# A change to a kernel

A Trainium2 kernel in Tile. Each change is traced through the code before it is run; then its result is given, and at the end why.

## The inputs

From the reference program:

~~~python
D_MODEL = 1024
BATCH = 1
SEQ = 1024
DEPTH = 1
CHUNK = 64
EPS = 1e-6
D_FF = 2816
S5_WIDTH = D_MODEL
S5_GROUP = 16
S5_GROUPS = S5_WIDTH // S5_GROUP
S5_STATE = 64
D_INNER = 2 * D_MODEL
SSD_HEADDIM = 64
SSD_HEADS = D_INNER // SSD_HEADDIM
SSD_GROUPS = 8
SSD_HPG = SSD_HEADS // SSD_GROUPS
SSD_STATE = 128
CONV_K = 4
CONV_DIM = D_INNER + 2 * SSD_GROUPS * SSD_STATE
N_BRANCH = 2
IN_SPLITS = (S5_WIDTH, D_INNER, CONV_DIM, SSD_HEADS, N_BRANCH * D_MODEL)
D_IN = S5_WIDTH + D_INNER + CONV_DIM + SSD_HEADS + N_BRANCH * D_MODEL
kernel_name = "hybrid_s5_ssd_gated_macaron"
~~~

The reference program's inputs, by name, type and shape:

~~~text
x: float32 [1, 1024, 1024]
ffn1_norm: float32 [1, 1024]
ffn1_w_gate: float32 [1, 1024, 2816]
ffn1_w_up: float32 [1, 1024, 2816]
ffn1_w_down: float32 [1, 2816, 1024]
mix_norm: float32 [1, 1024]
w_in: float32 [1, 1024, 9248]
conv_w: float32 [1, 4, 4096]
conv_b: float32 [1, 4096]
s5_A_re: float32 [1, 64, 64]
s5_A_im: float32 [1, 64, 64]
s5_log_dt: float32 [1, 64]
s5_B_re: float32 [1, 64, 64, 16]
s5_B_im: float32 [1, 64, 64, 16]
s5_C_re: float32 [1, 64, 16, 64]
s5_C_im: float32 [1, 64, 16, 64]
s5_D: float32 [1, 1024]
s5_w_glu: float32 [1, 1024, 1024]
s5_b_glu: float32 [1, 1024]
ssd_A_log: float32 [1, 32]
ssd_dt_bias: float32 [1, 32]
ssd_D: float32 [1, 32]
ssd_norm: float32 [1, 2048]
w_proj_s5: float32 [1, 1024, 1024]
w_proj_ssd: float32 [1, 2048, 1024]
b_gate: float32 [1, 2048]
w_out: float32 [1, 1024, 1024]
ffn2_norm: float32 [1, 1024]
ffn2_w_gate: float32 [1, 1024, 2816]
ffn2_w_up: float32 [1, 1024, 2816]
ffn2_w_down: float32 [1, 2816, 1024]
final_norm: float32 [1024]
~~~

## The kernel

This version passes the check below. Parts that the changes do not touch are left out, as marked.

~~~python
from contextlib import ExitStack
import concourse.bass as bass
import concourse.tile as tile
from concourse import mybir
F32 = mybir.dt.float32
F32R = mybir.dt.float32r
I32 = mybir.dt.int32
AF = mybir.ActivationFunctionType
ALU = mybir.AluOpType
PSUM = bass.MemoryType.PSUM
DRAM = bass.MemoryType.DRAM
D = 1024
L = 1024
KT = 8
NH = 2
TW = 512
DFF = 2816
NF = DFF // 128
EPS = 1e-6
NG = 8
NCH = 8
NCONST, NCP = 528, 272
# ... lines 23 to 30 left out
U0, Z0, XS0, B0, C0, G0 = 0, 8, 24, 40, 48, 56
# ... lines 32 to 36 left out
class Block:
    def __init__(self, tc, I, ctx):
        self.tc, self.nc, self.I, self.ctx = tc, tc.nc, I, ctx
        nc = self.nc
        pool = lambda name, bufs, **kw: ctx.enter_context(tc.tile_pool(name=name, bufs=bufs, reuse_waits="tile", **kw))
        self.cp = pool("cp", 1)
        self.wp = pool("wp", 2)
        self.hp = pool("hp", 16)
        self.psA = pool("psA", 5, space=PSUM)
        self.psB = pool("psB", 3, space=PSUM)
        self.nname = 0
        cp = self.cp
        self.consts = cp.tile([128, NCP], F32, name="consts")
        nc.scalar.dma_start(out=self.consts, in_=I["consts"][:, 0:NCP])
        self.ident = self.consts[:, 0:128]
        self.tri = self.consts[:, 128:256]
        self.mask16 = self.consts[:, 256:272]
        self.ones = cp.tile([128, 128], F32, name="ones")
        nc.gpsimd.memset(self.ones, 1.0)
        self.gains = cp.tile([128, 4 * KT], F32, name="gains")
        nc.scalar.dma_start(out=self.gains, in_=I["gains"])
        self.bgate = cp.tile([128, 16], F32, name="bgate")
        nc.scalar.dma_start(out=self.bgate, in_=I["bgate"])
        self.bglu = cp.tile([128, 8], F32, name="bglu")
        nc.scalar.dma_start(out=self.bglu, in_=I["bglu"])
        for b in (self.bgate, self.bglu):
            nc.vector.tensor_scalar(out=b, in0=b, scalar1=0.5, scalar2=None, op0=ALU.mult)
        self.magic = cp.tile([128, 4], I32, name="magic")
        nc.gpsimd.memset(self.magic, 0x5F3759DF)
    def nm(self, s):
        self.nname += 1
        return f"{s}_{self.nname}"
    def pool(self, name, bufs, **kw):
# ... lines 70 to 82 stand in the diff
        t.matmul(ps, lhsT=whi, rhs=xlo, start=False, stop=False)
        t.matmul(ps, lhsT=wlo, rhs=xhi, start=False, stop=last)
    def split(self, src, pool, tag, bufs=None):
        nc = self.nc
        kw = dict(bufs=bufs) if bufs else {}
        hi = pool.tile([128, TW], F32R, name=self.nm(tag + "h"), tag=tag + "h", **kw)
        nc.scalar.copy(hi, src)
        lo = pool.tile([128, TW], F32R, name=self.nm(tag + "l"), tag=tag + "l", **kw)
        nc.vector.tensor_tensor(out=lo, in0=src, in1=hi.bitcast(F32), op=ALU.subtract)
        return hi, lo
    def rstd_bcast(self, ssum, n, rb=None):
        nc, p = self.nc, self.np_
        pst = self.psB.tile([128, 4], F32, name=self.nm("pst"), tag="b")
        for t in range(4):
            nc.tensor.matmul(pst[:, t:t + 1], lhsT=ssum[:, t * 128:(t + 1) * 128], rhs=self.ones[:, 0:1],
                             start=True, stop=True)
        v = p.tile([128, 4], F32, name=self.nm("v"), tag="nv", bufs=2)
        nc.vector.tensor_scalar(out=v, in0=pst, scalar1=1.0 / n, scalar2=EPS, op0=ALU.mult, op1=ALU.add)
        yi = p.tile([128, 4], I32, name=self.nm("yi"), tag="nyi", bufs=2)
        nc.vector.tensor_scalar(out=yi, in0=v.bitcast(I32), scalar1=1, scalar2=None, op0=ALU.logical_shift_right)
        nc.vector.tensor_tensor(out=yi, in0=self.magic, in1=yi, op=ALU.subtract)
        y = yi.bitcast(F32)
        t1 = p.tile([128, 4], F32, name=self.nm("nt"), tag="nt", bufs=2)
        nv = p.tile([128, 4], F32, name=self.nm("nhv"), tag="nhv", bufs=2)
        nc.vector.tensor_scalar(out=nv, in0=v, scalar1=-0.5, scalar2=None, op0=ALU.mult)
        for _ in range(4):
            nc.vector.tensor_tensor(out=t1, in0=y, in1=y, op=ALU.mult)
            nc.vector.tensor_tensor(out=t1, in0=t1, in1=nv, op=ALU.mult)
            nc.vector.scalar_tensor_tensor(out=y, in0=t1, scalar=1.5, in1=y, op0=ALU.add, op1=ALU.mult)
        dg = p.tile([128, TW], F32, name=self.nm("dg"), tag="ndg", bufs=1)
        for t in range(4):
            nc.gpsimd.tensor_scalar(out=dg[:, t * 128:(t + 1) * 128], in0=self.ident, scalar1=y[:, t:t + 1],
                                    scalar2=None, op0=ALU.mult)
        psr = self.psB.tile([128, TW], F32, name=self.nm("psr"), tag="b")
        nc.tensor.matmul(psr, lhsT=self.ones, rhs=dg, start=True, stop=True)
        if rb is None:
            rb = p.tile([128, TW], F32, name=self.nm("rb"), tag="nrb", bufs=2)
        nc.scalar.copy(rb, psr)
        return rb
    def sumsq(self, tiles):
        nc, p = self.nc, self.np_
        ss = p.tile([128, TW], F32, name=self.nm("ss"), tag="nss", bufs=2)
        for i, x in enumerate(tiles):
            if i == 0:
                nc.scalar.activation(ss, x, AF.Square)
# ... lines 128 to 187 stand in the diff
        kw = dict(op1=op1) if op1 is not None else {}
        (eng or self.nc.vector).tensor_scalar(out=out, in0=x, scalar1=s1, scalar2=s2, op0=op0, **kw)
    def tt(self, out, a, b, op, eng=None):
# ... lines 191 to 202 stand in the diff
        self.stt(t, k, -LN2HI, t, M, A)
        self.stt(t, k, -LN2LO, t, M, A)
        self.ts(q, t, 1.0 / 5040, M)
        for c in (1 / 720, 1 / 120, 1 / 24, 1 / 6, 0.5, 1.0):
            self.stt(q, q, c, t, A, M)
        self.ts(t, k, 0.5, M, MAGIC, A)
        self.ts(t, t, MAGIC, S)
        self.tt(k, k, t, S)
        self.ts(bi, t, 127.0, A, 8388608.0, M)
        self.stt(q, q, 1.0, bi.bitcast(F32), A, M)
        self.ts(bi, k, 127.0, A, 8388608.0, M)
        self.tt(out, q, bi.bitcast(F32), M)
    def mix_consts(self, cp):
        nc, I = self.nc, self.I
        self.convw = cp.tile([128, 160], F32, name="convw")
        nc.scalar.dma_start(out=self.convw, in_=I["convw"])
        self.ssdn = cp.tile([128, 16], F32, name="ssdn")
        nc.scalar.dma_start(out=self.ssdn, in_=I["ssdn"])
# ... lines 221 to 267 stand in the diff
        self.stt(q, q, 2.0, e, A, M)
        self.stt(v, v, 0.0, q, ALU.max, A)
        self.dth = cp.tile([128, n], F32, name="dth")
        self.ts(self.dth, v, 0.5, M)
        self.tt(r3(v), r3(v), bc(aneg, NCH, 1), M)
        pc = self.psB.tile([128, TW], F32, name=self.nm("pc"), tag="b")
        nc.tensor.matmul(pc[:, 0:n], lhsT=self.tri, rhs=v, start=True, stop=True)
        nc.tensor.matmul(pc[:, n:2 * n], lhsT=self.ones, rhs=v, start=True, stop=True)
        pd = self.psB.tile([128, TW], F32, name=self.nm("pcd"), tag="b")
        nc.tensor.matmul(pd[:, 0:n], lhsT=suf, rhs=v, start=True, stop=True)
# ... lines 278 to 305 stand in the diff
            res = []
            for hf, ps in enumerate(self.lin(w, h)):
                xp = sp.tile([128, TW + 3], F32, name=self.nm("xp"), tag="xp", bufs=2)
                if hf == 0:
# ... lines 310 to 316 stand in the diff
                for i in range(3):
                    self.stt(v, xp[:, i:i + TW], cw[i], v, M, A)
                th = sp.tile([128, TW], F32, name=self.nm("th"), tag="th", bufs=2)
                nc.scalar.activation(th, v, AF.Tanh, scale=0.5)
                self.stt(v, th, 1.0, v, A, M)
                res.append(v)
            out[key] = res
        return out
    def ssd_scan(self, g, xb, sp):
        nc, pe = self.nc, self.nc.tensor
        M, A, S = ALU.mult, ALU.add, ALU.subtract
        st = None
        for c in range(NCH):
            hf, o = c // 4, (c % 4) * 128
            sl = slice(o, o + 128)
            x0, x1, Bt, Ct = (xb[k][hf] for k in ("x0", "x1", "B", "C"))
            col = slice(c * 32 + 4 * g, c * 32 + 4 * g + 4)
            h4 = lambda a: a.rearrange("p (h i) -> p h i", h=4)
            e = sp.tile([128, 512], F32, name=self.nm("e"), tag="e", bufs=3)
            nc.scalar.dma_start(out=e, in_=self.acD[c * NG + g:c * NG + g + 1, :].to_broadcast([128, 512]))
            for hh in range(4):
                cc = c * 32 + 4 * g + hh
                self.ts(e[:, hh * 128:(hh + 1) * 128], e[:, hh * 128:(hh + 1) * 128], self.acum[:, cc:cc + 1], S,
# ... lines 340 to 352 left out
            for hh in range(4):
                q = slice(hh * 64, (hh + 1) * 64)
                pe.matmul(Y[:, q], lhsT=e[:, hh * 128:(hh + 1) * 128], rhs=xdt[:, q], start=True, stop=True)
# ... lines 356 to 358 left out
            if c < NCH - 1:
                bt = sp.tile([128, 128], F32, name=self.nm("bt"), tag="bt", bufs=2)
                nc.scalar.activation(bt, T[:, 256:384], AF.Copy, scale=0.5)
                xw = sp.tile([128, 256], F32, name=self.nm("xw"), tag="xw", bufs=2)
                self.tt(h4(xw), h4(xdt), bc(self.de[:, col], 64, 2), M, eng=nc.gpsimd)
                pe.matmul(Z[:, 0:256], lhsT=bt, rhs=xw, start=True, stop=True)
                new = sp.tile([128, 256], F32, name=self.nm("st"), tag="st", bufs=2)
                if c == 0:
                    nc.scalar.copy(new, Z[:, 0:256])
                else:
                    self.tt(h4(new), h4(st), bc(self.dec[:, col], 64, 2), M, eng=nc.gpsimd)
                    self.tt(new, Z[:, 0:256], new, A)
            y = sp.tile([128, 256], F32, name=self.nm("y"), tag="y", bufs=2)
            if c:
                self.tt(h4(y), h4(Y[:, 256:512]), bc(self.ea[:, col], 64, 2), M)
                self.tt(y, Y[:, 0:256], y, A)
            else:
                nc.scalar.copy(y, Y[:, 0:256])
            for i, xt in enumerate((x0, x1)):
                pe.transpose(Z[:, 256 + i * 128:384 + i * 128], y[:, i * 128:(i + 1) * 128], self.ident)
                self.stt(xt[:, sl], xt[:, sl], self.dhead[:, 2 * g + i:2 * g + i + 1],
# ... lines 380 to 437 stand in the diff
        n = 1
        for v in shape[1:]:
            n *= v
        names = "abc"[:len(shape) - 1]
        def tmp():
            t = p.tile([128, n], F32, name=self.nm(tag), tag=tag, bufs=3)
            if len(names) == 1:
                return t
            pat = "p (" + " ".join(names) + ") -> p " + " ".join(names)
            return t.rearrange(pat, **{c: v for c, v in zip(names, shape[1:])})
        t1, t2, t3 = tmp(), tmp(), tmp()
        self.tt(t1, ai, bi, M, eng)
        self.tt(t2, ar, br, M, eng)
        self.tt(t3, ar, bi, M, eng)
        t4 = tmp()
        self.tt(outr, t2, t1, S, eng)
        self.tt(t4, ai, br, M, eng)
        if neg:
            self.ts(t4, t4, -1.0, M, eng=eng)
            self.tt(outi, t4, t3, S, eng)
        else:
            self.tt(outi, t3, t4, A, eng)
    def s5_params(self, p, p2):
        nc, I, pe = self.nc, self.I, self.nc.tensor
        M, A, S = ALU.mult, ALU.add, ALU.subtract
        G = nc.gpsimd
        col = lambda nme: p.tile([128, 32], F32, name=nme)
        par = p.tile([128, 96], F32, name="s5par")
# ... lines 466 to 474 stand in the diff
        self.stt(r, k, -PI2A, th, M, A)
        self.stt(r, k, -PI2B, r, M, A)
        self.stt(r, k, -PI2C, r, M, A)
        self.ts(r, r, 0.5, M)
        r2, sn, cs = col("s5r2"), col("s5sn"), col("s5cs")
        self.tt(r2, r, r, M)
        self.ts(sn, r2, -1.0 / 39916800, M)
        for c in (1.0 / 362880, -1.0 / 5040, 1.0 / 120, -1.0 / 6):
            self.stt(sn, sn, c, r2, A, M)
        self.stt(sn, sn, 1.0, r, A, M)
        self.ts(cs, r2, 1.0 / 479001600, M)
        for c in (-1.0 / 3628800, 1.0 / 40320, -1.0 / 720, 1.0 / 24, -0.5):
            self.stt(cs, cs, c, r2, A, M)
        self.ts(cs, cs, 1.0, A)
        co, si = col("s5co"), col("s5si")
        self.stt(si, sn, 2.0, cs, M, M)
        self.tt(co, sn, sn, M)
        self.ts(co, co, -2.0, M, 1.0, A)
# ... lines 493 to 496 left out
        self.tt(pwr[:, :, 1], mag, co, M)
        self.tt(pwi[:, :, 1], mag, si, M)
# ... lines 499 to 531 left out
        for _ in range(3):
# ... lines 533 to 545 left out
        for ft in range(8):
# ... lines 547 to 586 left out
    def s5_load(self, ft, p):
        nc = self.nc
        win = p.tile([128, 2, 512], F32, name=self.nm("win"), tag="win", bufs=1)
        nc.scalar.dma_start(out=win, in_=self.winD[ft])
        K = p.tile([128, 8, 128], F32, name=self.nm("K"), tag="K", bufs=1)
        src = self.kD[ft].rearrange("(g m) c -> m g c", m=16)
        for j in range(8):
            nc.scalar.dma_start(out=K[16 * j:16 * j + 16], in_=src[:, :, 128 - 16 * j:256 - 16 * j])
        wo = self.wo[ft % 2]
        for g2 in range(2):
            nc.scalar.dma_start(out=wo[64 * g2:64 * g2 + 64, :, :, 128 * g2:128 * g2 + 128],
                                in_=self.woD[ft, 64 * g2:64 * g2 + 64])
        E = p.tile([128, 2, 512], F32, name=self.nm("E"), tag="E", bufs=1)
        nc.scalar.dma_start(out=E, in_=self.eD[ft])
        return win, K, wo, E
    def s5_consts(self, p):
        nc = self.nc
        self.wo = []
        for i in range(2):
            w = p.tile([128, 2, 4, 256], F32, name=f"wo{i}")
            nc.gpsimd.memset(w, 0.0)
            self.wo.append(w)
        self.mask01 = p.tile([128, 128], F32, name="mask01")
        nc.gpsimd.memset(self.mask01, 1.0)
        nc.gpsimd.memset(self.mask01[:, 0:1], 0.0)
        self.m8 = p.tile([128, 32], F32, name="m8")
        nc.scalar.dma_start(out=self.m8, in_=self.m8D)
    def s5_u(self, ft, h, p):
# ... lines 615 to 621 stand in the diff
        M, A, S = ALU.mult, ALU.add, ALU.subtract
        win, K, wo, E = recs
        us = uT.rearrange("p (c j) -> p j c", j=8)
        uc = p.tile([128, L], F32, name=self.nm("uc"), tag="uc", bufs=1)
        for b in range(2):
            ps = self.psB.tile([128, TW], F32, name=self.nm("pu"), tag="b")
            for j in range(4):
                pe.transpose(ps[:, j * 128:(j + 1) * 128], us[:, 4 * b + j, :], self.ident)
            nc.scalar.copy(uc.rearrange("c (g j m) -> c j g m", g=8, j=8)[:, 4 * b:4 * b + 4],
                           ps.rearrange("c (j g m) -> c j g m", j=4, g=8))
        U = p.tile([128, 8, 128], F32, name=self.nm("U"), tag="U", bufs=1)
        for b in range(2):
            ps = self.psB.tile([128, TW], F32, name=self.nm("pv"), tag="b")
            for g in range(4):
                gg = 4 * b + g
                pe.transpose(ps[:, g * 128:(g + 1) * 128], uc[:, gg * 128:(gg + 1) * 128], self.ident)
            nc.scalar.copy(U[:, 4 * b:4 * b + 4, :].rearrange("p g c -> p (g c)"), ps)
        sin = []
        for i in range(2):
# ... lines 641 to 646 left out
            sin.append(ps)
# ... lines 648 to 664 left out
            s = p.tile([128, TW], F32, name=self.nm("sp"), tag="s5s", bufs=2)
            nc.gpsimd.memset(q3(s)[:, :, 0:1], 0.0)
            sp_.append(s)
        x1, x2 = tl(), tl()
        self.tt(x1, Er, qr, M)
        self.tt(x2, Ei, qi, M)
        self.tt(q3(sp_[0])[:, :, 1:128], q3(x1)[:, :, 0:127], q3(x2)[:, :, 0:127], S, nc.gpsimd)
# ... lines 672 to 675 left out
        yc = p.tile([128, L], F32, name=self.nm("yc"), tag="yc", bufs=1)
        for b in range(2):
            ps = self.psB.tile([128, TW], F32, name=self.nm("py"), tag="b")
# ... lines 679 to 687 left out
            nc.scalar.copy(yc.rearrange("c (j g m) -> c g j m", g=8, j=8)[:, 4 * b:4 * b + 4],
                           ps.rearrange("c (g j m) -> c g j m", g=4, j=8))
        gt = p.tile([128, L], F32, name=self.nm("gt"), tag="gt", bufs=1)
        for b in range(2):
            ps = self.psB.tile([128, TW], F32, name=self.nm("pg"), tag="b")
            for j in range(4):
                pe.transpose(ps[:, j * 128:(j + 1) * 128], yc[:, (4 * b + j) * 128:(4 * b + j + 1) * 128], self.ident)
            nc.scalar.activation(gt.rearrange("p (c j) -> p j c", j=8)[:, 4 * b:4 * b + 4, :],
                                 ps.rearrange("p (j c) -> p j c", j=4), AF.Gelu_apprx_tanh)
# ... lines 697 to 705 stand in the diff
        nc = self.nc
        M, A = ALU.mult, ALU.add
        uT = self.s5_u(0, h, p)
        for ft in range(8):
            recs = self.s5_load(ft, p)
            nxt = self.s5_u(ft + 1, h, p) if ft < 7 else None
            with self.tc.high_priority(800):
                self.s5_scan(ft, uT, recs, p)
            uT = nxt
            for hf, t in enumerate(self.gate(1, ft, h, p)):
                a = acc[ft][hf]
                self.tt(a, a, rb[hf], M)
                self.stt(a, t, 1.0, a, A, M)
            for hf, t in enumerate(self.gate(0, ft, h, p)):
                nc.gpsimd.dma_start(out=self.thD[ft, hf], in_=t)
    def glu(self, p, yp):
        nc = self.nc
        M, A, S = ALU.mult, ALU.add, ALU.subtract
        g = [[None] * KT for _ in range(NH)]
        for k in range(KT):
            raw = p.tile([128, L], F32, name=self.nm("graw"), tag="graw", bufs=2)
            nc.scalar.dma_start(out=raw, in_=self.gD[k])
            for hf in range(NH):
                g[hf][k] = self.split(raw[:, hf * TW:(hf + 1) * TW], self.hp, "h")
        y = [[None] * KT for _ in range(NH)]
        for m in range(KT):
            w = self.unit(self.I["w_glu"][m])
            for hf, ps in enumerate(self.lin(w, g)):
                th = p.tile([128, TW], F32, name=self.nm("gl"), tag="gl", bufs=2)
# ... lines 735 to 737 left out
                self.stt(th, th, 1.0, gg, A, M)
                hi = yp.tile([128, TW], F32R, name=self.nm("ysh"), tag="ysh", bufs=16)
                nc.scalar.activation(hi, th, AF.Copy, scale=0.5)
                lo = yp.tile([128, TW], F32R, name=self.nm("ysl"), tag="ysl", bufs=16)
                self.stt(lo, th, 0.5, hi.bitcast(F32), M, S)
                y[hf][m] = (hi, lo)
        return y
    def merge(self, y, acc, p):
        nc = self.nc
        M, A, S = ALU.mult, ALU.add, ALU.subtract
        out = [[None] * KT for _ in range(NH)]
        for m in range(KT):
            w = self.unit(self.I["w_ps5"][m])
            for hf, ps in enumerate(self.lin(w, y)):
                t = p.tile([128, TW], F32, name=self.nm("mt"), tag="gl", bufs=2)
                nc.scalar.dma_start(out=t, in_=self.thD[m, hf])
                self.stt(t, t, 1.0, ps, A, M)
                a = acc[m][hf]
                self.tt(t, t, a, A, nc.gpsimd)
                hi = self.hp.tile([128, TW], F32R, name=self.nm("mh"), tag="hh")
                nc.scalar.activation(hi, t, AF.Copy, scale=0.5)
                lo = self.hp.tile([128, TW], F32R, name=self.nm("ml"), tag="hl")
                self.stt(lo, t, 0.5, hi.bitcast(F32), M, S)
                out[hf][m] = (hi, lo)
# ... lines 762 to 769 stand in the diff
                for m in range(KT):
                    nc.sync.dma_start(out=x[m][hf], in_=src[m, hf])
            return x
        self.dr = self.ctx.enter_context(self.tc.tile_pool(name="dr", bufs=1, space=DRAM))
# ... lines 774 to 800 stand in the diff
                    for hf in range(NH):
                        rb.append(self.rstd_bcast(self.sss[hf], 2 * D, self.sss[hf]))
            with self.pool("s5m", 1) as p:
                self.s5_consts(p)
                self.s5_phase(h, acc, rb, p)
            with self.pool("yp", 16) as yp, self.pool("gp", 2) as gp:
                y = self.glu(gp, yp)
                mg = self.merge(y, acc, gp)
# ... lines 809 to 825 stand in the diff
    return np.ascontiguousarray(v.reshape(-1, 128).T)
def lay_unit(w, cols=None):
    import numpy as np
    if cols is not None:
        w = w[:, cols]
    k, m = w.shape
    return np.ascontiguousarray(
        w.reshape(KT, 128, m // 128, 128).transpose(2, 1, 0, 3).reshape(m // 128, 128, 1024))
def lay_down(w):
# ... lines 835 to 841 stand in the diff
    a = {k: np.asarray(v) for k, v in a.items()}
    a = {k: (v if k in ("x", "final_norm") else v[0]) for k, v in a.items()}
    ins = {}
    ins["x"] = np.ascontiguousarray(a["x"][0].T.reshape(KT, 128, NH, TW).transpose(0, 2, 1, 3))
    ins["gains"] = lay_cols(np.stack([a[k] for k in ("ffn1_norm", "mix_norm", "ffn2_norm", "final_norm")]))
    i = np.arange(128)
    c = np.zeros((128, NCONST), f32)
    c[:, 0:128] = np.eye(128)
    c[:, 128:256] = i[:, None] <= i[None, :]
    c[:, 256:272] = i[:, None] % 16 == np.arange(16)[None, :]
    after, upto = i[:, None] > 63, i[:, None] <= i[None, :]
    c[:, 272:400] = np.where(after & upto, 1, np.where(~after & ~upto, -1, 0))
    c[:, 400:528] = i[:, None] > i[None, :]
    ins["consts"] = c
    for s in ("1", "2"):
        ins[f"f{s}gate"] = lay_unit(a[f"ffn{s}_w_gate"])
        ins[f"f{s}up"] = lay_unit(a[f"ffn{s}_w_up"])
        ins[f"f{s}down"] = lay_down(a[f"ffn{s}_w_down"])
    w = a["w_in"]
    ins["w_in"] = lay_unit(np.concatenate([w[:, :7168], w[:, 7200:]], axis=1))
    ins["wdt"] = np.ascontiguousarray(w[:, 7168:7200].reshape(KT, 128, 32).transpose(1, 0, 2).reshape(128, 256))
    ins["dtpar"] = np.ascontiguousarray(
        np.broadcast_to(np.concatenate([a["ssd_dt_bias"], a["ssd_A_log"]])[None], (128, 64)))
    ins["convw"] = np.ascontiguousarray(
        np.concatenate([a["conv_w"], a["conv_b"][None]]).reshape(5, 32, 128).transpose(2, 1, 0).reshape(128, 160))
# ... lines 867 to 874 left out
    ldt = np.broadcast_to(a["s5_log_dt"][:, None], (64, 64))
# ... lines 876 to 898 left out
~~~

## The check

Each version is built for the chip and then run in the instruction-level simulator with its race detector on. The run must end, and the outputs must be finite and agree with the reference within bounds. A version can fail by a data race, a semaphore race, a deadlock, NaN or inf, wrong values, a read of memory that it has not written, or a refusal by the build. The simulator fills memory that was never written with NaN and refuses most reads of bytes that still belong to an earlier tile. Tile gives a tile its slot at its first write; tiles of one tag take their slots in the order in which the code first writes them, while other ready work may be reordered; a deadlock over slots is found when the kernel is built.

## Change 1, to the kernel above

~~~diff
--- before.py
+++ after.py
@@ -70,13 +70,17 @@
         return self.tc.tile_pool(name=name, bufs=bufs, reuse_waits="tile", **kw)
     def unit(self, src):
         nc = self.nc
-        raw = self.wp.tile([128, 1024], F32, name=self.nm("wraw"), tag="raw")
+        raw = self.wp.tile([128, 1024], F32, name=self.nm("wraw"), tag="raw", bufs=2)
         nc.sync.dma_start(out=raw, in_=src)
-        hi = self.wp.tile([128, 1024], F32R, name=self.nm("whi"), tag="whi")
-        nc.scalar.copy(hi, raw)
-        lo = self.wp.tile([128, 1024], F32R, name=self.nm("wlo"), tag="wlo")
-        nc.vector.tensor_tensor(out=lo, in0=raw, in1=hi.bitcast(F32), op=ALU.subtract)
-        return hi, lo
+        res = []
+        for i in range(2):
+            r = raw[:, i * TW:(i + 1) * TW]
+            hi = self.wp.tile([128, TW], F32R, name=self.nm("whi"), tag="whi", bufs=3)
+            nc.scalar.copy(hi, r)
+            lo = self.wp.tile([128, TW], F32R, name=self.nm("wlo"), tag="wlo", bufs=3)
+            nc.vector.tensor_tensor(out=lo, in0=r, in1=hi.bitcast(F32), op=ALU.subtract)
+            res.append((hi, lo))
+        return res
     def mm3(self, ps, whi, wlo, xhi, xlo, first, last):
         t = self.nc.tensor
         t.matmul(ps, lhsT=whi, rhs=xhi, start=first, stop=False)
@@ -128,60 +132,64 @@
                 continue
             sq = p.tile([128, TW], F32, name=self.nm("sq"), tag="nsq", bufs=2)
             nc.scalar.activation(sq, x, AF.Square)
-            nc.vector.tensor_tensor(out=ss, in0=ss, in1=sq, op=ALU.add)
+            nc.gpsimd.tensor_tensor(out=ss, in0=ss, in1=sq, op=ALU.add)
         return ss
-    def norm_split(self, x, hf, gidx):
-        return [self.split(h, self.hp, "h") for h in self.norm_half_iter(x, hf, gidx)]
-    def norm_half_iter(self, x, hf, gidx):
-        nc, p = self.nc, self.np_
-        rb = self.rstd_bcast(self.sumsq([x[k][hf] for k in range(KT)]), D)
+    def norm(self, x, gidx, rp=None):
+        nc = self.nc
+        hs = [[None] * KT for _ in range(NH)]
         for k in range(KT):
-            h = p.tile([128, TW], F32, name=self.nm("hn"), tag="nhn", bufs=2)
-            nc.vector.scalar_tensor_tensor(out=h, in0=x[k][hf], scalar=self.gains[:, gidx * KT + k:gidx * KT + k + 1],
-                                           in1=rb, op0=ALU.mult, op1=ALU.mult)
-            yield h
-    def lin(self, u, h, halves=(0, 1), pool=None):
-        hi, lo = u
-        res = []
-        for hf in halves:
-            ps = (pool or self.psA).tile([128, TW], F32, name=self.nm("ps"), tag="a")
-            for k in range(KT):
-                c = slice(k * 128, (k + 1) * 128)
-                self.mm3(ps, hi[:, c], lo[:, c], h[hf][k][0], h[hf][k][1], k == 0, k == KT - 1)
-            res.append(ps)
+            gc = self.gains[:, gidx * KT + k:gidx * KT + k + 1]
+            for hf in range(NH):
+                hi = self.hp.tile([128, TW], F32R, name=self.nm("hh"), tag="hh")
+                nc.scalar.activation(hi, x[k][hf], AF.Copy, scale=gc)
+                lo = self.hp.tile([128, TW], F32R, name=self.nm("hl"), tag="hl")
+                self.stt(lo, x[k][hf], gc, hi.bitcast(F32), ALU.mult, ALU.subtract)
+                hs[hf][k] = (hi, lo)
+        rb = []
+        for hf in range(NH):
+            r = None if rp is None else rp.tile([128, TW], F32, name=self.nm("rbm"), tag="rbm", bufs=2)
+            rb.append(self.rstd_bcast(self.sumsq([x[k][hf] for k in range(KT)]), D, r))
+        return hs, rb
+    def lin(self, u, h):
+        res = [self.psA.tile([128, TW], F32, name=self.nm("ps"), tag="a") for _ in range(NH)]
+        for i, (hi, lo) in enumerate(u):
+            for hf in range(NH):
+                for k in range(4):
+                    c = slice(k * 128, (k + 1) * 128)
+                    kk = 4 * i + k
+                    self.mm3(res[hf], hi[:, c], lo[:, c], h[hf][kk][0], h[hf][kk][1], kk == 0, kk == KT - 1)
         return res
-    def ffn(self, x, h, pre, fp, side=None):
-        nc = self.nc
+    def down(self, src, act, order=None):
+        w = [q for i in range(2) for q in self.unit(src[i])]
+        for m, hf in order or [(m, hf) for m in range(KT) for hf in range(NH)]:
+            hi, lo = w[m // 2]
+            ps = self.psA.tile([128, TW], F32, name=self.nm("pd"), tag="a")
+            for kt in range(2):
+                c = slice(kt * 256 + (m % 2) * 128, kt * 256 + (m % 2) * 128 + 128)
+                self.mm3(ps, hi[:, c], lo[:, c], act[hf][kt][0], act[hf][kt][1], kt == 0, kt == 1)
+            yield m, hf, ps
+    def ffn(self, x, h, rb, pre, fp, side=None, final=False):
+        nc = self.nc
+        M = ALU.mult
         gate, up, down = (self.I[pre + s] for s in ("gate", "up", "down"))
         for c in range(NF // 2):
-            act = []
+            act = [[None] * 2 for _ in range(NH)]
             for ft in range(2):
                 f = 2 * c + ft
-                pg = self.lin(self.unit(gate[f]), h)
                 sil = []
-                for hf in range(NH):
+                for hf, pg in enumerate(self.lin(self.unit(gate[f]), h)):
                     s = fp.tile([128, TW], F32, name=self.nm("sil"), tag="sil", bufs=3)
-                    nc.scalar.activation(s, pg[hf], AF.Silu)
+                    self.tt(s, pg, rb[hf], M)
+                    nc.scalar.activation(s, s, AF.Silu)
+                    self.tt(s, s, rb[hf], M, nc.gpsimd)
                     sil.append(s)
-                pu = self.lin(self.unit(up[f]), h)
-                aa = []
-                for hf in range(NH):
+                for hf, pu in enumerate(self.lin(self.unit(up[f]), h)):
                     a = fp.tile([128, TW], F32, name=self.nm("a"), tag="act", bufs=2)
-                    nc.vector.tensor_tensor(out=a, in0=pu[hf], in1=sil[hf], op=ALU.mult)
-                    aa.append(self.split(a, fp, "a", bufs=4))
-                act.append(aa)
-            du = [self.unit(down[2 * c + mh]) for mh in range(2)]
-            last = c == NF // 2 - 1
-            order = [(mh, m, hf) for hf in range(NH) for mh in range(2) for m in range(4)] if last else \
-                    [(mh, m, hf) for mh in range(2) for m in range(4) for hf in range(NH)]
-            for mh, m, hf in order:
-                hi, lo = du[mh]
-                ps = self.psA.tile([128, TW], F32, name=self.nm("pd"), tag="a")
-                for kt in range(2):
-                    cc = slice(kt * 512 + m * 128, kt * 512 + m * 128 + 128)
-                    self.mm3(ps, hi[:, cc], lo[:, cc], act[kt][hf][0], act[kt][hf][1], kt == 0, kt == 1)
-                xt = x[4 * mh + m][hf]
-                nc.vector.scalar_tensor_tensor(out=xt, in0=ps, scalar=0.5, in1=xt, op0=ALU.mult, op1=ALU.add)
+                    self.tt(a, pu, sil[hf], M)
+                    act[hf][ft] = self.split(a, fp, "a", bufs=4)
+            order = [(m, hf) for hf in range(NH) for m in range(KT)] if final and c == NF // 2 - 1 else None
+            for m, hf, ps in self.down(down[2 * c:2 * c + 2], act, order):
+                self.stt(x[m][hf], ps, 0.5, x[m][hf], M, ALU.add)
             if side is not None:
                 next(side, None)
     def ts(self, out, x, s1, op0, s2=None, op1=None, eng=None):
@@ -191,12 +199,11 @@
         (eng or self.nc.vector).tensor_tensor(out=out, in0=a, in1=b, op=op)
     def stt(self, out, a, s, b, op0, op1):
         self.nc.vector.scalar_tensor_tensor(out=out, in0=a, scalar=s, in1=b, op0=op0, op1=op1)
-    def exp(self, p, out, x, n):
+    def exp(self, tmp, out, x):
         M, A, S = ALU.mult, ALU.add, ALU.subtract
-        t = p.tile([128, n], F32, name=self.nm("et"), tag="et")
-        k = p.tile([128, n], F32, name=self.nm("ek"), tag="ek")
-        q = p.tile([128, n], F32, name=self.nm("eq"), tag="eq")
-        bi = p.tile([128, n], I32, name=self.nm("eb"), tag="eb")
+        n = x.shape[1]
+        t, k, q = (tmp(c, n) for c in ("et", "ek", "eq"))
+        bi = tmp("eb", n, I32)
         self.ts(t, x, -104.0, ALU.max, 89.0, ALU.min)
         self.ts(k, t, LOG2E, M, MAGIC, A)
         self.ts(k, k, MAGIC, S)
@@ -221,47 +228,55 @@
         self.dhead = cp.tile([128, 16], F32, name="dhead")
         nc.scalar.dma_start(out=self.dhead, in_=I["dhead"])
         nc.vector.tensor_scalar(out=self.dhead, in0=self.dhead, scalar1=0.5, scalar2=None, op0=ALU.mult)
-    def ssd_dt(self, h, p, cp):
+    def ssd_dt_in(self, h, rb, tp):
         nc, I = self.nc, self.I
-        M, A, S = ALU.mult, ALU.add, ALU.subtract
-        n = NCH * 32
-        wd = p.tile([128, 256], F32, name="wdt")
+        self.tmp = lambda nme, n=512, dt=F32: tp.tile([128, 512], dt, name=self.nm(nme), tag="acc")[:, 0:n]
+        wd = self.tmp("wdt", 256)
         nc.scalar.dma_start(out=wd, in_=I["wdt"])
-        whi = p.tile([128, 256], F32R, name="wdth")
+        whi = self.wp.tile([128, TW], F32R, name="wdth", tag="whi", bufs=3)[:, 0:256]
         nc.scalar.copy(whi, wd)
-        wlo = p.tile([128, 256], F32R, name="wdtl")
-        self.tt(wlo, wd, whi.bitcast(F32), S)
-        par = p.tile([128, 64], F32, name="dtpar")
-        nc.scalar.dma_start(out=par, in_=I["dtpar"])
-        cc = p.tile([128, NCONST - NCP], F32, name="dtconst")
-        nc.scalar.dma_start(out=cc, in_=I["consts"][:, NCP:NCONST])
-        tric, suf = cc[:, 0:128], cc[:, 128:256]
-        dtT = p.tile([32, L], F32, name="dtT")
+        wlo = self.wp.tile([128, TW], F32R, name="wdtl", tag="wlo", bufs=3)[:, 0:256]
+        self.tt(wlo, wd, whi.bitcast(F32), ALU.subtract)
+        dtT = []
         for hf in range(NH):
             ps = self.psA.tile([128, TW], F32, name=self.nm("psdt"), tag="a")
             for k in range(KT):
                 c = slice(k * 32, (k + 1) * 32)
                 self.mm3(ps[0:32, :], whi[:, c], wlo[:, c], h[hf][k][0], h[hf][k][1], k == 0, k == KT - 1)
-            nc.scalar.copy(dtT[:, hf * TW:(hf + 1) * TW], ps[0:32, :])
+            dtT.append(self.tmp("dtT"))
+            self.tt(dtT[hf][0:32, :], ps[0:32, :], rb[hf][0:32, :], ALU.mult)
+        return dtT
+    def ssd_dt(self, dtT, cp):
+        nc, I = self.nc, self.I
+        M, A, S = ALU.mult, ALU.add, ALU.subtract
+        n = NCH * 32
+        tmp = self.tmp
+        par = tmp("dtpar", 64)
+        nc.scalar.dma_start(out=par, in_=I["dtpar"])
+        cc = tmp("dtconst", 256)
+        nc.scalar.dma_start(out=cc, in_=I["consts"][:, NCP:NCONST])
+        tric, suf = cc[:, 0:128], cc[:, 128:256]
         pt = self.psB.tile([128, TW], F32, name=self.nm("pt"), tag="b")
         for c in range(NCH):
-            nc.tensor.transpose(pt[:, c * 32:(c + 1) * 32], dtT[:, c * 128:(c + 1) * 128], self.ident[0:32, 0:32])
-        v = p.tile([128, n], F32, name="dtv")
+            nc.tensor.transpose(pt[:, c * 32:(c + 1) * 32], dtT[c // 4][0:32, (c % 4) * 128:(c % 4 + 1) * 128],
+                                self.ident[0:32, 0:32])
+        v = tmp("dtv", n)
         r3 = lambda a: a.rearrange("p (c h) -> p c h", h=32)
         self.tt(r3(v), r3(pt[:, 0:n]), bc(par[:, 0:32], NCH, 1), A)
-        aneg = p.tile([128, 32], F32, name="aneg")
-        self.exp(p, aneg, par[:, 32:64], 32)
-        self.ts(aneg, aneg, -1.0, M)
-        e = p.tile([128, n], F32, name="spe")
-        self.ts(e, v, -1.0, M)
-        self.tt(e, e, v, ALU.min)
-        self.exp(p, e, e, n)
-        d = p.tile([128, n], F32, name="spd")
+        e = tmp("spe", n + 32)
+        self.ts(e[:, 0:n], v, -1.0, M)
+        self.tt(e[:, 0:n], e[:, 0:n], v, ALU.min)
+        nc.vector.tensor_copy(e[:, n:n + 32], par[:, 32:64])
+        self.exp(tmp, e, e)
+        aneg = tmp("aneg", 32)
+        self.ts(aneg, e[:, n:n + 32], -1.0, M)
+        e = e[:, 0:n]
+        d = tmp("spd", n)
         self.ts(d, e, 2.0, A)
         nc.vector.reciprocal(d, d)
         self.tt(e, e, d, M)
         self.tt(d, e, e, M)
-        q = p.tile([128, n], F32, name="spq")
+        q = tmp("spq", n)
         self.ts(q, d, 2.0 / 17, M)
         for c in (15, 13, 11, 9, 7, 5, 3):
             self.stt(q, q, 2.0 / c, d, A, M)
@@ -278,28 +293,28 @@
         nc.tensor.matmul(pd[:, n:2 * n], lhsT=tric, rhs=v, start=True, stop=True)
         self.acum = cp.tile([128, n], F32, name="acum")
         nc.scalar.copy(self.acum, pd[:, n:2 * n])
-        self.dec3 = cp.tile([128, 3 * n], F32, name="dec3")
-        nc.scalar.copy(self.dec3[:, 0:2 * n], pc)
-        nc.scalar.copy(self.dec3[:, 2 * n:3 * n], pd[:, 0:n])
-        for i in range(3):
-            self.exp(p, self.dec3[:, i * n:(i + 1) * n], self.dec3[:, i * n:(i + 1) * n], n)
-        self.ea, self.dec, self.de = (self.dec3[:, i * n:(i + 1) * n] for i in range(3))
-        self.ts(self.ea, self.ea, 0.5, M)
         pa = self.psB.tile([128, TW], F32, name=self.nm("pa"), tag="b")
         for i in range(2):
             nc.tensor.transpose(pa[:, i * 128:(i + 1) * 128], self.acum[:, i * 128:(i + 1) * 128], self.ident)
-        at = p.tile([128, 256], F32, name="acT")
+        at = tmp("acT", 256)
         nc.scalar.copy(at, pa[:, 0:256])
         self.acD = self.dr.tile([NCH * NG, 512], F32, name="acD")
         for i in range(2):
             nc.scalar.dma_start(out=self.acD[i * 32:(i + 1) * 32, :].rearrange("a (h j) -> (a h) j", h=4),
                                 in_=at[:, i * 128:(i + 1) * 128])
+        dec3 = cp.tile([128, 3 * n], F32, name="dec3")
+        nc.scalar.copy(dec3[:, 0:2 * n], pc)
+        nc.scalar.copy(dec3[:, 2 * n:3 * n], pd[:, 0:n])
+        self.ea, self.dec, self.de = (dec3[:, i * n:(i + 1) * n] for i in range(3))
+        self.exp(tmp, dec3[:, 0:2 * n], dec3[:, 0:2 * n])
+        self.exp(tmp, self.de, self.de)
+        self.ts(self.ea, self.ea, 0.5, M)
     def ssd_in(self, g, h, sp):
         nc = self.nc
         M, A = ALU.mult, ALU.add
         out = {}
-        for key, u, t in (("B", B0 + g, 16 + g), ("C", C0 + g, 24 + g), ("x0", XS0 + 2 * g, 2 * g),
-                          ("x1", XS0 + 2 * g + 1, 2 * g + 1)):
+        for key, u, t in (("x0", XS0 + 2 * g, 2 * g), ("x1", XS0 + 2 * g + 1, 2 * g + 1), ("B", B0 + g, 16 + g),
+                          ("C", C0 + g, 24 + g)):
             w = self.unit(self.I["w_in"][u])
             cw = [self.convw[:, t * 5 + i:t * 5 + i + 1] for i in range(5)]
             prev = None
@@ -310,7 +325,7 @@
                     nc.gpsimd.memset(xp[:, 0:3], 0.0)
                 else:
                     nc.scalar.copy(xp[:, 0:3], prev[:, TW:TW + 3])
-                nc.scalar.copy(xp[:, 3:TW + 3], ps)
+                self.tt(xp[:, 3:TW + 3], ps, self.rb[hf], M)
                 prev = xp
                 v = sp.tile([128, TW], F32, name=self.nm("xbc"), tag="xbc" + key, bufs=4 if key[0] == "x" else 3)
                 self.ts(v, xp[:, 3:TW + 3], cw[3], M, cw[4], A)
@@ -380,58 +395,63 @@
                          Z[:, 256 + i * 128:384 + i * 128], M, A)
             if c < NCH - 1:
                 st = new
-    def ssd_z(self, g, h, xb, sp):
+    def ssd_z(self, g, h, sp):
+        nc = self.nc
+        out = [[None] * 2 for _ in range(NH)]
+        for i in range(2):
+            w = self.unit(self.I["w_in"][Z0 + 2 * g + i])
+            for hf, ps in enumerate(self.lin(w, h)):
+                z = sp.tile([128, TW], F32, name=self.nm("z"), tag="z", bufs=4)
+                self.tt(z, ps, self.rb[hf], ALU.mult)
+                th = sp.tile([128, TW], F32, name=self.nm("th"), tag="th", bufs=2)
+                nc.scalar.activation(th, z, AF.Tanh, scale=0.5)
+                self.stt(z, th, 1.0, z, ALU.add, ALU.mult)
+                out[hf][i] = z
+        return out
+    def ssd_y(self, g, z, xb, sp):
         nc = self.nc
         M, A, S = ALU.mult, ALU.add, ALU.subtract
         out = [[None] * 2 for _ in range(NH)]
-        for i in range(2):
-            ft = 2 * g + i
-            w = self.unit(self.I["w_in"][Z0 + ft])
-            gcol = self.ssdn[:, ft:ft + 1]
-            for hf, ps in enumerate(self.lin(w, h)):
-                th = sp.tile([128, TW], F32, name=self.nm("th"), tag="th", bufs=2)
-                nc.scalar.activation(th, ps, AF.Tanh, scale=0.5)
-                z = sp.tile([128, TW], F32, name=self.nm("z"), tag="z", bufs=4)
-                self.stt(z, th, 1.0, ps, A, M)
-                self.stt(z, z, 0.5, xb["x%d" % i][hf], M, M)
+        for hf in range(NH):
+            for i in range(2):
+                ft = 2 * g + i
+                gcol = self.ssdn[:, ft:ft + 1]
+                zz = z[hf][i]
+                self.stt(zz, zz, 0.5, xb["x%d" % i][hf], M, M)
                 sq = sp.tile([128, TW], F32, name=self.nm("sq"), tag="th", bufs=2)
-                nc.scalar.activation(sq, z, AF.Square)
+                nc.scalar.activation(sq, zz, AF.Square)
                 self.tt(self.sss[hf], self.sss[hf], sq, A, eng=nc.gpsimd)
                 hi = sp.tile([128, TW], F32R, name=self.nm("yh"), tag="yh", bufs=4)
-                nc.scalar.activation(hi, z, AF.Copy, scale=gcol)
+                nc.scalar.activation(hi, zz, AF.Copy, scale=gcol)
                 lo = sp.tile([128, TW], F32R, name=self.nm("yl"), tag="yl", bufs=4)
-                self.stt(lo, z, gcol, hi.bitcast(F32), M, S)
+                self.stt(lo, zz, gcol, hi.bitcast(F32), M, S)
                 out[hf][i] = (hi, lo)
         return out
-    def ssd_proj(self, g, y, acc):
-        nc = self.nc
-        for mh in range(2):
-            hi, lo = self.unit(self.I["w_pssd"][2 * g + mh])
-            for m in range(4):
-                for hf in range(NH):
-                    ps = self.psA.tile([128, TW], F32, name=self.nm("pp"), tag="a")
-                    for kt in range(2):
-                        cc = slice(kt * 512 + m * 128, kt * 512 + m * 128 + 128)
-                        self.mm3(ps, hi[:, cc], lo[:, cc], y[hf][kt][0], y[hf][kt][1], kt == 0, kt == 1)
-                    a = acc[4 * mh + m][hf]
-                    if g == 0:
-                        nc.scalar.copy(a, ps)
-                    else:
-                        self.tt(a, ps, a, ALU.add)
-    def ssd(self, h, acc, sp, ap):
+    def ssd_proj(self, g, y, acc, ap):
+        nc = self.nc
+        for m, hf, ps in self.down(self.I["w_pssd"][2 * g:2 * g + 2], y):
+            if g == 0:
+                acc[m][hf] = ap.tile([128, TW], F32, name=self.nm("acc"), tag="acc")
+                nc.scalar.copy(acc[m][hf], ps)
+            else:
+                self.tt(acc[m][hf], ps, acc[m][hf], ALU.add)
+    def ssd(self, h, acc, sp, ap, cp):
         nc = self.nc
         self.sss = []
         for hf in range(NH):
             s = ap.tile([128, TW], F32, name=f"sss{hf}", bufs=1)
             nc.gpsimd.memset(s, 0.0)
             self.sss.append(s)
+        dtT = self.ssd_dt_in(h, self.rb, ap)
         xb = self.ssd_in(0, h, sp)
+        self.ssd_dt(dtT, cp)
         for g in range(NG):
+            z = self.ssd_z(g, h, sp)
             nxt = self.ssd_in(g + 1, h, sp) if g + 1 < NG else None
             with self.tc.high_priority(2000):
                 self.ssd_scan(g, xb, sp)
-            y = self.ssd_z(g, h, xb, sp)
-            self.ssd_proj(g, y, acc)
+            y = self.ssd_y(g, z, xb, sp)
+            self.ssd_proj(g, y, acc, ap)
             xb = nxt
     def cmul(self, p, outr, outi, ar, ai, br, bi, shape, eng=None, tag="cm", neg=False):
         M, A, S = ALU.mult, ALU.add, ALU.subtract
@@ -466,9 +486,10 @@
         nc.scalar.dma_start(out=par, in_=I["s5par"])
         lr, li, ldt = par[:, 0:32], par[:, 32:64], par[:, 64:96]
         dt, mag, th, k, r = col("s5dt"), col("s5mag"), col("s5th"), col("s5k"), col("s5r")
-        self.exp(p, dt, ldt, 32)
+        tmp = lambda nme, n, dt=F32: p.tile([128, 32], dt, name=self.nm(nme), tag=nme, bufs=1)
+        self.exp(tmp, dt, ldt)
         self.tt(mag, lr, dt, M)
-        self.exp(p, mag, mag, 32)
+        self.exp(tmp, mag, mag)
         self.tt(th, li, dt, M)
         self.ts(k, th, INV2PI, M, MAGIC, A)
         self.ts(k, k, MAGIC, S)
@@ -615,7 +636,7 @@
         nc = self.nc
         uT = p.tile([128, L], F32, name=self.nm("uT"), tag="uT", bufs=2)
         for hf, ps in enumerate(self.lin(self.unit(self.I["w_in"][U0 + ft]), h)):
-            nc.scalar.copy(uT[:, hf * TW:(hf + 1) * TW], ps)
+            self.tt(uT[:, hf * TW:(hf + 1) * TW], ps, self.rb[hf], ALU.mult)
         return uT
     def s5_scan(self, ft, uT, recs, p):
         nc, pe = self.nc, self.nc.tensor
@@ -697,9 +718,10 @@
         nc.scalar.dma_start(out=self.gD[ft], in_=gt)
     def gate(self, i, m, h, p):
         res = []
-        for ps in self.lin(self.unit(self.I["w_in"][G0 + 8 * i + m]), h):
+        for hf, ps in enumerate(self.lin(self.unit(self.I["w_in"][G0 + 8 * i + m]), h)):
             t = p.tile([128, TW], F32, name=self.nm("gth"), tag="gth", bufs=2)
-            self.nc.scalar.activation(t, ps, AF.Tanh, scale=0.5, bias=self.bgate[:, 8 * i + m:8 * i + m + 1])
+            self.tt(t, ps, self.rb[hf], ALU.mult)
+            self.nc.scalar.activation(t, t, AF.Tanh, scale=0.5, bias=self.bgate[:, 8 * i + m:8 * i + m + 1])
             res.append(t)
         return res
     def s5_phase(self, h, acc, rb, p):
@@ -762,8 +784,6 @@
         return out
     def block(self, out):
         nc, I = self.nc, self.I
-        xp = lambda nme: self.pool(nme, 1)
-        names = [[(m, hf) for hf in range(NH)] for m in range(KT)]
         def xtiles(p, src):
             x = [[p.tile([128, TW], F32, name=self.nm("x"), tag=f"x{m}{hf}") for hf in range(NH)] for m in range(KT)]
             for hf in range(NH):
@@ -774,27 +794,25 @@
         xD = self.dr.tile([KT, NH, 128, TW], F32, name="xD")
         self.thD = self.dr.tile([KT, NH, 128, TW], F32, name="thD")
         self.gD = self.dr.tile([KT, 128, L], F32, name="gD")
+        rbp = self.ctx.enter_context(self.pool("rbp", 1))
         with self.pool("f1", 1) as fp, self.pool("s5a", 1) as pa, self.pool("s5b", 1) as pb:
             self.np_ = fp
             x = xtiles(fp, I["x"])
-            h = [self.norm_split(x, hf, 0) for hf in range(NH)]
+            h, rb = self.norm(x, 0)
             side = self.s5_params(pa, pb)
-            self.ffn(x, h, "f1", fp, side)
+            self.ffn(x, h, rb, "f1", fp, side)
             for _ in side:
                 pass
-            h = []
-            for hf in range(NH):
-                h.append(self.norm_split(x, hf, 1))
-                for m in range(KT):
+            h, self.rb = self.norm(x, 1, rbp)
+            for m in range(KT):
+                for hf in range(NH):
                     nc.gpsimd.dma_start(out=xD[m, hf], in_=x[m][hf])
         with self.pool("acc", 16) as ap:
-            acc = [[ap.tile([128, TW], F32, name=self.nm("acc"), tag="acc") for _ in range(NH)] for _ in range(KT)]
+            acc = [[None] * NH for _ in range(KT)]
             with self.pool("cm", 1) as cm:
                 self.mix_consts(cm)
-                with self.pool("dtp", 1) as p:
-                    self.ssd_dt(h, p, cm)
                 with self.pool("sp", 2) as sp:
-                    self.ssd(h, acc, sp, ap)
+                    self.ssd(h, acc, sp, ap, cm)
                 rb = []
                 with self.pool("nrm", 1) as npool:
                     self.np_ = npool
@@ -809,17 +827,16 @@
             f2 = self.ctx.enter_context(self.pool("f2", 1, side="right"))
             self.np_ = f2
             x = xtiles(f2, xD)
-            h = []
-            for hf in range(NH):
-                for m in range(KT):
-                    w = self.unit(I["w_out"][m])
-                    ps = self.lin(w, mg, (hf,))[0]
+            for m in range(KT):
+                for hf, ps in enumerate(self.lin(self.unit(I["w_out"][m]), mg)):
                     self.tt(x[m][hf], ps, x[m][hf], ALU.add)
-                h.append(self.norm_split(x, hf, 2))
-        self.ffn(x, h, "f2", self.ctx.enter_context(self.pool("f2b", 1, side="right")))
+            h, rb = self.norm(x, 2)
+        self.ffn(x, h, rb, "f2", self.ctx.enter_context(self.pool("f2b", 1, side="right")), final=True)
         for hf in range(NH):
-            for m, t in enumerate(self.norm_half_iter(x, hf, 3)):
-                nc.sync.dma_start(out=out[m, hf], in_=t)
+            rb = self.rstd_bcast(self.sumsq([x[m][hf] for m in range(KT)]), D)
+            for m in range(KT):
+                self.stt(x[m][hf], x[m][hf], self.gains[:, 3 * KT + m:3 * KT + m + 1], rb, ALU.mult, ALU.mult)
+                nc.sync.dma_start(out=out[m, hf], in_=x[m][hf])
 def lay_cols(v):
     import numpy as np
     v = np.asarray(v)
@@ -835,7 +852,7 @@
     import numpy as np
     f = w.shape[0] // 256
     return np.ascontiguousarray(
-        w.reshape(f, 2, 128, 2, 512).transpose(0, 3, 2, 1, 4).reshape(2 * f, 128, 1024))
+        w.reshape(f, 2, 128, 2, 2, 256).transpose(0, 3, 2, 4, 1, 5).reshape(2 * f, 128, 1024))
 def layout(a):
     import numpy as np
     f32 = np.float32
~~~

### Trace

1. The hunks, in the diff's order.
   - `unit`: `raw` has 2 buffers. `hi`/`lo` become two half tiles of [128,512] each, in tags `whi`/`wlo` with `bufs=3`.
   - `sumsq` adds on GpSimd. `norm` writes x·gain into `hh`/`hl` and returns `rb` separately.
   - `lin` holds two `a` banks of psA and walks two half units. `down` is new: it takes four half units and an optional `order`. `ffn` applies `rb` to the products and gains `final`.
   - `exp` takes an allocator.
   - `ssd_dt` is split; its temporaries move into tag `acc`, and `wdth`/`wdtl` into `whi`/`wlo`. `dec3` is computed after the `acD` stores.
   - `ssd_in` changes key order and multiplies by `self.rb`. `ssd_z` is split into `ssd_z` and `ssd_y`. `ssd_proj` uses `down` and allocates `acc` late.
   - `s5_params`, `s5_u` and `gate` follow the new interfaces. `block` adds pool `rbp`, drops per-half norms and passes `final=True` for f2.
   - `lay_down` changes its column order.

2. `unit` and `lin`. `r = raw[:, i*TW:(i+1)*TW]`: half 0 holds k = 0..3 and half 1 holds k = 4..7, 128 columns each. In `lin`, `kk = 4*i + k` starts at 0 (start=True) and ends at 7 (last). Each `res[hf]` is a separate [128,512] fp32 tile of 2048 bytes, one full bank, so two open groups do not share written-bits. psA has 5 slots and two are open. The third half tile of `whi` can be converted while the first two are read. This part is sound.

3. Does `down` match `lay_down`? The reshape is (f, 2 kt, 128 p, 2 mh, 2 mq, 256), transposed by (0,3,2,4,1,5) to (f, mh, p, mq, kt, 256). Unit mh has column mq·512 + kt·256 + j. `unit` cuts at 512, so `w[2*mh+mq]` covers output columns 256·(2mh+mq) onward. For m = 5, `w[2]` is used with c = kt·256 + 128, which gives output column 512+128 = 640 = 5·128. It matches.

4. The slots in `down`, in the usual order. `w = [q for i in range(2) for q in self.unit(src[i])]` names four `whi` tiles, w0..w3, against `bufs=3`. The first write of w3 needs a release of an earlier tile. With `order=None`, m = 0 and m = 1 for both halves read only w0. Their products are (0,0), (0,1), (1,0), (1,1), four psA tiles, each emptied by an `stt` whose operands exist. After the fourth, w0 has no reader left, so w3 is written, well before (6,0) needs it. The copy of w3 stands earlier in the code than those matmuls, but it can be held back while other ready work goes on. The first ten chunks of f2, all of f1 and the SSD projection therefore close.

5. The same slots in the last chunk of f2. `order = [(m, hf) for hf in range(NH) for m in range(KT)] if final and c == NF // 2 - 1 else None`, with NF = 22, applies at c = 10. The order is (0,0), (1,0), ..., (7,0), (0,1), ..., (7,1). The readers are:
   - w0: (0,0), (1,0), (0,1), (1,1)
   - w1: (2,0), (3,0), (2,1), (3,1)
   - w2: (4,0), (5,0), (4,1), (5,1)
   - w3: (6,0), (7,0), (6,1), (7,1)

   After (5,0), positions 0 to 5 are done and w0, w1, w2 hold all three slots, each with two readers still ahead. Position 6 is (6,0) and needs w3. w3 can get a slot only after the last reader of w0, which is (1,1) at position 9.

6. Could the scheduler bring (0,1) and (1,1) forward past (6,0)? Each product allocates `ps = self.psA.tile(..., tag="a")`, and tiles of one tag are first written in code order. The first write of the `ps` for (6,0) must precede that of (0,1). That write is a matmul with `lhsT=whi` from w3. So w3 waits for w0's release, w0's release waits for (1,1), (1,1)'s `ps` waits behind (6,0)'s `ps`, and that waits for w3. The five psA slots do not help: the block is order, not count. The `wlo` tag, too, has three slots for its four tiles. No timing choice opens the cycle. The replaced code kept two whole units in two `whi` slots, so its half-major order had all weights resident.

7. Do w0..w2 really occupy all slots, or could w3 be written first? First writes in `whi` go in code order, so w3 comes last of the four, and any earlier tile from `up` is gone. Three slots cannot hold four live tiles. The cycle stands.

8. `norm` and rstd. `hi` and `lo` hold x·gain, and each linear product is multiplied by `rb`, constant over input features, so factoring it out is exact algebra. In `ffn`, `s = pg·rb`, Silu, then `s·rb`, then `pu·s`: the second rb belongs to `up`. `nrb` has 2 slots for the two rb tiles, live through the ffn; the final rstd tiles come after those readers. `rbm` has its own 2 slots. GpSimd touches only SBUF in these adds and products, which suits its lack of a PSUM port.

9. `acc` as temporaries. Order: wdt, dtT×2, par, cc, v, e, four from `exp`, aneg, d, q, at (15 tiles), then two more `exp` calls of four, 23 in all, against 16 slots. Tile 17 can take the slot of wdt, whose readers precede it, and later ones follow the same way. The real `acc` tiles are first written in `ssd_proj(0)`, when every temporary has its readers behind it. `exp(tmp, e, e)` reads x only in its first operation, and columns 256..287 are filled by the `tensor_copy` before. No fault shows.

10. `ssd_z`/`ssd_y`. Four z tiles per group in `bufs=4` are read by `ssd_y(g)` before `ssd_z(g+1)` writes in code. `acum` is written before `pa` reads it, and pc and pd are live until `dec3` while `pa` takes the third psB bank. The middle of `ssd_scan` is left out and is not judged.

11. Weighing. The arithmetic and layout hold. One fault is certain on every schedule: the last f2 chunk needs four weight half tiles live together in three slots, while the PSUM tag order prevents early release. It is a cycle over slots, which the build finds before any simulated value exists, so the forecast is a deadlock.

Verdict before the run: it deadlocks (chance of passing: 4 in 100).

### Result

The version deadlocked.

~~~text
DeadlockException: Deadlock detected!
Tile whi_4550_23815 (needed by I-23816, InstTensorCopy from kernel.py::79) is waiting for a slot of tag 'whi' of pool 'wp' (bufs=3); all of that tag's slots are held by whi_4543_23801, whi_4545_23805, whi_4548_23811.
If the tiles on a line above must be live at the same time, raise bufs= for their tag or give some of them another tag.
  line 910, in kernel: with tile.TileContext(nc) as tc:
~~~

## Trying a fix

Steps 5 and 6 found it: `whi_4550` is w3, while `whi_4543`, `whi_4545` and `whi_4548`, w0 to w2, fill `bufs=3`. A repair must finish w0 in both halves before w3; reordering takes no SBUF, unlike a fourth buffer per tag.

~~~diff
--- before.py
+++ after.py
@@ -188,5 +188,6 @@
                     self.tt(a, pu, sil[hf], M)
                     act[hf][ft] = self.split(a, fp, "a", bufs=4)
-            order = [(m, hf) for hf in range(NH) for m in range(KT)] if final and c == NF // 2 - 1 else None
+            order = [(m, hf) for ms in (range(2), range(2, KT)) for hf in range(NH) for m in ms] \
+                if final and c == NF // 2 - 1 else None
             for m, hf, ps in self.down(down[2 * c:2 * c + 2], act, order):
                 self.stt(x[m][hf], ps, 0.5, x[m][hf], M, ALU.add)
~~~

The first four products, (0,0), (1,0), (0,1) and (1,1), are all of w0's readers. Its slot then goes to w3, and w1, w2 and w3 fit three slots through the half-major remainder. All 16 products still occur once, and `wlo` follows the same order. No space is added. The remaining risk is a race or a wrong value elsewhere that the build's stop hid; the trace found none in the printed lines. Chance of passing: 88 in 100.

The patched version passed the check.

The pass confirms the slot cycle and places it in the order that only the last f2 chunk takes; the patched version was not run on a chip. The patch cures the fault. Products (0,1) and (1,1) now precede the rest of half 0, which gives up part of the half-major order. "A repair must finish w0 in both halves before w3" is too strong: a fourth slot in each of `whi` and `wlo` would also hold w3, though its space is untested, and finishing w1 or w2 in both halves first would free a slot as well.

## Why change 1 failed

The check's rules decide the case: a tile gets its slot at its first write, and tiles of one tag are first written in code order. A weight tile read again late therefore keeps its slot, and the output tag bars its later readers from moving ahead. Before the change, both units of `du` fitted the two slots that `wp` gives each tag, so the half-major order needed no release in between.

On a chip. The build stops while the instructions are being ordered, so no program exists and nothing reaches a chip.

The trace in hindsight. Steps 5 and 6 decided the case, and both hold. Step 4 rightly separated the usual order, where w0 is free after four products; the patched version brings that release into the last chunk. Its words "each emptied by an `stt`" are true of `ffn` only: the SSD projection empties its PSUM tiles with `nc.scalar.copy` or `self.tt`, which leaves the step's conclusion unchanged. The counts in step 9 (15, then 23 tiles) recount correctly.

The pass of the patched version, in which the rest of this change stands, shows in the simulator that the rewritten norm, the `lay_down` layout and the temporaries in tag `acc` work together; no run tested them one by one. Step 10 left the unprinted part of `ssd_scan` unjudged, and the pass covers it only as part of the whole.

To carry over. When a loop order revisits tiles of one tag, go through its positions. At each one, take the tiles in first-write order up to the latest that has been needed by then, count those that still have a read at that position or later, and compare the count with `bufs`, for every order the loop can take. A tile that is not needed yet may wait for its slot, as w3 does in the usual order. Then check whether the first-write order of the output tag stops the later readers from running early.
